# A change to a kernel

A Trainium2 kernel in Tile. Each change is traced through the code before it is run; then its result is given, and at the end why.

## The inputs

From the reference program:

~~~python
D_MODEL = 1024
BATCH = 1
SEQ = 1024
DEPTH = 1
N_META = 16
CONV_WIDTH = 3
D_CONV = D_MODEL
CONV_GROUPS = 16
SB_HEAD_DIM = 64
SB_HEADS = 16
D_ATTN = SB_HEADS * SB_HEAD_DIM
N_BRANCH = 2
D_IN = 3 * D_CONV + 3 * D_ATTN + N_BRANCH * D_MODEL
D_FF = 2816
Q_BLOCK = 128
RMS_EPS = 1e-6
kernel_name = "hybrid_shortconv_stickbreaking_convffn_block"
_drawn_inputs = setup_inputs
def setup_inputs(seed: int = 0) -> dict:
    key = jax.random.key(seed)
    ks = jax.random.split(key, 16)
    f32 = jnp.float32
    def normal(k, shape, scale):
        return jax.random.normal(k, shape, f32) * scale
    def gain(k):
        return 1.0 + normal(k, (DEPTH, D_MODEL), 0.05)
    return {
        "x": normal(ks[0], (BATCH, SEQ, D_MODEL), 1.0),
        "meta_tokens": normal(ks[1], (N_META, D_MODEL), 1.0),
        "g_pre_mix": gain(ks[2]),
        "w_in": normal(ks[3], (DEPTH, D_MODEL, D_IN), D_MODEL ** -0.5),
        "conv_w_mix": normal(ks[4], (DEPTH, CONV_WIDTH, D_CONV), CONV_WIDTH ** -0.5),
        "w_proj_conv": normal(ks[5], (DEPTH, D_CONV, D_MODEL), D_CONV ** -0.5),
        "w_proj_attn": normal(ks[6], (DEPTH, D_ATTN, D_MODEL), D_ATTN ** -0.5),
        "b_gate": normal(ks[7], (DEPTH, N_BRANCH, D_MODEL), 0.02),
        "w_out": normal(ks[8], (DEPTH, D_MODEL, D_MODEL), D_MODEL ** -0.5),
        "g_post_mix": gain(ks[9]),
        "g_pre_ffn": gain(ks[10]),
        "w_up_gate": normal(ks[11], (DEPTH, D_MODEL, 2 * D_FF), D_MODEL ** -0.5),
        "conv_w_ffn": normal(ks[12], (DEPTH, CONV_WIDTH, D_FF), CONV_WIDTH ** -0.5),
        "w_down": normal(ks[13], (DEPTH, D_FF, D_MODEL), D_FF ** -0.5),
        "g_post_ffn": gain(ks[14]),
    }
def setup_inputs(seed=0):
    import zlib
    import numpy as np
    out = dict(_drawn_inputs(seed))
    spreads = {}
    factors = {'b_gate': 8.0}
    for name, (base, spread) in spreads.items():
        noise = np.random.default_rng([zlib.crc32(name.encode()), seed]).standard_normal(out[name].shape)
        drawn = base * np.exp(spread * noise) if base else spread * noise
        out[name] = __import__('jax').numpy.asarray(drawn.astype(out[name].dtype))
    for name, factor in factors.items():
        out[name] = (out[name] * factor).astype(out[name].dtype)
    return out
~~~

## The kernel

This version passes the check below.

~~~python
from contextlib import ExitStack
import concourse.bass as bass
import concourse.tile as tile
from concourse import mybir
from concourse.masks import make_identity
from concourse._compat import with_exitstack
F32 = mybir.dt.float32
F32R = mybir.dt.float32r
AF = mybir.ActivationFunctionType
ALU = mybir.AluOpType
PSUM = bass.MemoryType.PSUM
P = 128
D = 1024
KB = D // P
NMETA = 16
T0 = 14
NT = 1040
NQ = NT - T0
CH = NQ // 3
QB = CH // 3
NPAIR = 8
DFF = 2816
NFF = DFF // P
EPS = 1e-6
HALF = [(0, 258), (258, 256)]
NJ = 514
KEYS = [(0, P)] + [(P + QB * i, QB) for i in range(8)]
@with_exitstack
def block_kernel(ctx, tc, x, meta_tokens, g_pre_mix, w_in, channels, w_proj_conv,
                 w_proj_attn, w_out, g_post_mix, g_pre_ffn, w_up_gate, w_down,
                 g_post_ffn, out):
    nc = tc.nc
    def pool(name, bufs=1, side="left", space=None):
        kw = dict(name=name, bufs=bufs, reuse_waits="tile")
        if space is not None:
            kw["space"] = space
        else:
            kw["side"] = side
        return tc.tile_pool(**kw)
    const = ctx.enter_context(pool("const"))
    wpool = ctx.enter_context(pool("weights", 2, "right"))
    ident = const.tile([P, P], F32, name="ident")
    make_identity(nc, ident)
    par = const.tile([P, 40], F32, name="par")
    o_d = tc.dram_tile([D, NQ], F32, name="o_d")
    y_d = tc.dram_tile([D, NQ], F32, name="y_d")
    gc_d = tc.dram_tile([D, NQ], F32, name="gc_d")
    ga_d = tc.dram_tile([D, NQ], F32, name="ga_d")
    m_d = tc.dram_tile([D, NQ], F32, name="m_d")
    mm_d = tc.dram_tile([7, P, KB * QB], F32, name="mm_d")
    act_d = tc.dram_tile([DFF, D], F32, name="act_d")
    h_d = tc.dram_tile([NQ, D], F32, name="h_d")
    def split(hi, lo, src, lo_engine=None):
        nc.scalar.copy(hi, src)
        (lo_engine or nc.vector).tensor_tensor(lo, src, hi.bitcast(F32), op=ALU.subtract)
    def rstd_of(small, ssq, n):
        v = small.tile([P, 1], F32, name="v", tag="v")
        s = small.tile([P, 1], F32, name="s", tag="s")
        t = small.tile([P, 1], F32, name="t", tag="t")
        v, s, t, ssq = v[:n], s[:n], t[:n], ssq[:n]
        nc.vector.tensor_scalar(v, ssq, 1.0 / D, EPS, op0=ALU.mult, op1=ALU.add)
        nc.scalar.activation(s, v, AF.Sqrt)
        nc.vector.reciprocal(s, s)
        nc.vector.scalar_tensor_tensor(t, s, v, s, op0=ALU.mult, op1=ALU.mult)
        nc.vector.tensor_scalar(t, t, -0.5, 1.5, op0=ALU.mult, op1=ALU.add)
        nc.vector.tensor_tensor(s, s, t, op=ALU.mult)
        return s
    class Dense:
        def __init__(self, pspool, items):
            self.ps = pspool
            self.items = items
            self.raw, self.hl = {}, {}
            self.i, self.gen, self.total, self.later = 0, None, 0, []
        def defer(self, n, fn):
            self.later.append((self.total + n, fn))
        def flush(self, limit=None):
            while self.later and (limit is None or self.later[0][0] <= limit):
                self.later.pop(0)[1]()
        def load(self, i):
            if i < len(self.items) and i not in self.raw and i not in self.hl:
                w = self.items[i][0]
                raw = wpool.tile([P, D], F32, name="raw", tag="raw")
                nc.sync.dma_start(raw, w)
                self.raw[i] = raw
        def prep(self, i):
            if i < len(self.items) and i not in self.hl:
                self.load(i)
                raw = self.raw.pop(i)
                hi = wpool.tile([P, D], F32R, name="whi", tag="whi")
                lo = wpool.tile([P, D], F32R, name="wlo", tag="wlo")
                nc.scalar.copy(hi, raw)
                for a in range(0, D, 256):
                    c = slice(a, a + 256)
                    nc.gpsimd.tensor_tensor(lo[:, c], raw[:, c], hi[:, c].bitcast(F32),
                                            op=ALU.subtract)
                self.hl[i] = (hi, lo)
        def run(self, i):
            self.prep(i)
            self.prep(i + 1)
            self.load(i + 2)
            w, src, chunks, evac = self.items[i]
            hi, lo = self.hl[i]
            for ci, (a, n) in enumerate(chunks):
                ps = self.ps.tile([P, 512], F32, name="mm", tag="mm")[:, :n]
                for kb in range(KB):
                    wh = hi[:, kb * P:(kb + 1) * P]
                    wl = lo[:, kb * P:(kb + 1) * P]
                    xh, xl = src(kb, a, n)
                    nc.tensor.matmul(ps, wh, xh, start=(kb == 0), stop=False)
                    nc.tensor.matmul(ps, wh, xl, start=False, stop=False)
                    nc.tensor.matmul(ps, wl, xh, start=False, stop=(kb == KB - 1))
                    if kb < KB - 1:
                        yield
                evac(ci, a, n, ps)
                yield
            del self.hl[i]
        def chunk(self):
            return [self.step() for _ in range(8)][-1]
        def step(self):
            while self.i < len(self.items):
                if self.gen is None:
                    self.gen = self.run(self.i)
                try:
                    next(self.gen)
                    self.total += 1
                    self.flush(self.total)
                    return True
                except StopIteration:
                    self.gen = None
                    self.i += 1
            return False
        def until(self, i):
            while self.i < i and self.step():
                pass
            self.flush()
    def col_block(w, c):
        return w[c]
    psA = ctx.enter_context(ExitStack())
    ps_mm = psA.enter_context(pool("ps_mm", 3, space=PSUM))
    ps_z = psA.enter_context(pool("ps_z", 2, space=PSUM))
    ps_tp = psA.enter_context(pool("ps_tp", 2, space=PSUM))
    ps_av = psA.enter_context(pool("ps_av", 1, space=PSUM))
    xnt_ctx = ctx.enter_context(ExitStack())
    xnt_pool = xnt_ctx.enter_context(pool("xnt"))
    xnT = xnt_pool.tile([P, 2, KB, NT], F32R, name="xnT")
    upper = xnt_pool.tile([QB, NT], F32, name="upper")
    nc.gpsimd.memset(upper, 0.0)
    nc.gpsimd.affine_select(out=upper[:, NT - QB:], in_=upper[:, NT - QB:], pattern=[[-1, QB]],
                            compare_op=ALU.is_gt, fill=1.0, base=0, channel_multiplier=1)
    def to_features(dst_hi, dst_lo, src, n, pp):
        for j in range(2):
            tp = pp.tile([P, 512], F32, name="tp", tag="tp")
            for k in range(4):
                kb = 4 * j + k
                nc.tensor.transpose(tp[:, k * P:k * P + n], src[:n, kb * P:(kb + 1) * P],
                                    ident[:n, :n])
            tv = tp.rearrange("p (k n) -> p k n", k=4)[:, :, :n]
            split(dst_hi[:, 4 * j:4 * j + 4], dst_lo[:, 4 * j:4 * j + 4], tv)
    at_ctx = ctx.enter_context(ExitStack())
    heads = at_ctx.enter_context(pool("heads", 3, "right"))
    work = at_ctx.enter_context(pool("work", 2, "right"))
    def w_mix(k, b):
        return par[:, k * 8 + b:k * 8 + b + 1]
    def bias_gate(k, b):
        return par[:, 24 + k * 8 + b:24 + k * 8 + b + 1]
    def w_ffn(k, b):
        return par_ffn[:, k * NFF + b:k * NFF + b + 1]
    def conv3(dst, src, n, wt):
        nc.scalar.activation(dst, src[:, 2:2 + n], AF.Copy, scale=wt(2))
        nc.vector.scalar_tensor_tensor(dst, src[:, 1:1 + n], wt(1), dst, op0=ALU.mult, op1=ALU.add)
        nc.vector.scalar_tensor_tensor(dst, src[:, 0:n], wt(0), dst, op0=ALU.mult, op1=ALU.add)
    def src_x(kb, a, n):
        return xnT[:, 0, kb, a:a + n], xnT[:, 1, kb, a:a + n]
    CH_Q = [(T0, CH), (T0 + CH, CH), (T0 + 2 * CH, CH)]
    CH_C = [(T0 - 2, CH + 2), (T0 + CH, CH), (T0 + 2 * CH, CH)]
    CH_K = [(0, T0 + CH), (T0 + CH, CH), (T0 + 2 * CH, CH)]
    QH, QL, KK, V = {}, {}, {}, {}
    def item_q(p):
        def evac(ci, a, n, ps):
            if ci == 0:
                QH[p] = [heads.tile([P, NQ], F32R, name="qh", tag="qh") for _ in range(2)]
                QL[p] = [heads.tile([P, NQ], F32R, name="ql", tag="ql") for _ in range(2)]
                for h in range(2):
                    z0 = 64 * (1 - h)
                    nc.gpsimd.memset(QL[p][h][z0:z0 + 64, :].bitcast(F32), 0.0)
            c = slice(a - T0, a - T0 + n)
            for h in range(2):
                own, other = slice(64 * h, 64 * h + 64), slice(64 - 64 * h, 128 - 64 * h)
                hi, lo = QH[p][h], QL[p][h]
                nc.scalar.copy(hi[own, c], ps[own])
                nc.vector.tensor_copy(hi[other, c], ps[own])
                nc.vector.tensor_tensor(lo[own, c], ps[own], hi[own, c].bitcast(F32), op=ALU.subtract)
        return (col_block(w_in, 24 + p), src_x, CH_Q, evac)
    def item_k(p):
        def evac(ci, a, n, ps):
            if ci == 0:
                KK[p] = [heads.tile([P, NT], F32R, name="kk", tag="kk") for _ in range(2)]
            c = slice(a, a + n)
            for h in range(2):
                own, other = slice(64 * h, 64 * h + 64), slice(64 - 64 * h, 128 - 64 * h)
                k = KK[p][h]
                nc.scalar.copy(k[own, c], ps[own])
                nc.vector.tensor_tensor(k[other, c], ps[own], k[own, c].bitcast(F32), op=ALU.subtract)
        return (col_block(w_in, 32 + p), src_x, CH_K, evac)
    def item_v(p):
        st = {}
        def evac(ci, a, n, ps):
            if ci == 0:
                st["vt"] = work.tile([P, NT], F32, name="vt", tag="wk", bufs=4)
            vt = st["vt"]
            nc.scalar.copy(vt[:, a:a + n], ps)
            if ci < 2:
                return
            vv = heads.tile([P, 9, 2, P], F32R, name="vv", tag="vv", bufs=2)
            V[p] = vv
            def tokens(k0, kn, m):
                tp = ps_tp.tile([P, 512], F32, name="tp", tag="tp")
                for k in range(kn):
                    s0 = KEYS[k0 + k][0]
                    nc.tensor.transpose(tp[:m, k * P:(k + 1) * P], vt[:, s0:s0 + m], ident)
                tv = tp[:m, :kn * P].rearrange("p (k h d) -> p k h d", k=kn, h=2)
                split(vv[:m, k0:k0 + kn, :, 0:64], vv[:m, k0:k0 + kn, :, 64:128], tv)
            dense.defer(1, lambda: tokens(0, 4, P))
            dense.defer(2, lambda: tokens(4, 4, P))
            dense.defer(3, lambda: tokens(8, 1, QB))
        return (col_block(w_in, 40 + p), src_x, CH_K, evac)
    def items_conv(cb):
        st = {}
        def evac_c(ci, a, n, ps):
            if ci == 0:
                st["c"] = work.tile([P, NT], F32, name="cc", tag="wk", bufs=4)
            nc.scalar.copy(st["c"][:, a - 12:a - 12 + n], ps)
        def evac_h(ci, a, n, ps):
            c = st["c"][:, a - 12:a - 12 + n]
            nc.vector.tensor_tensor(c, c, ps, op=ALU.mult)
            if ci == 2:
                st["y"] = work.tile([P, NT], F32, name="yy", tag="wk", bufs=4)
                conv3(st["y"][:, :NQ], st["c"], NQ, lambda k: w_mix(k, cb))
        def evac_b(ci, a, n, ps):
            y = st["y"][:, a - T0:a - T0 + n]
            nc.vector.tensor_tensor(y, y, ps, op=ALU.mult)
            if ci == 2:
                nc.sync.dma_start(y_d[cb * P:(cb + 1) * P, :], st["y"][:, :NQ])
        return [(col_block(w_in, 8 + cb), src_x, CH_C, evac_c),
                (col_block(w_in, 16 + cb), src_x, CH_C, evac_h),
                (col_block(w_in, cb), src_x, CH_Q, evac_b)]
    def item_gate(which, ob):
        st = {}
        def evac(ci, a, n, ps):
            if ci == 0:
                st["g"] = gate_pool().tile([P, NT], F32, name="gt", tag="wk", bufs=gp["n"])
            g = st["g"]
            nc.scalar.activation(g[:, a - T0:a - T0 + n], ps, AF.Sigmoid, bias=bias_gate(which, ob))
            if ci == 2:
                nc.sync.dma_start((gc_d, ga_d)[which][ob * P:(ob + 1) * P, :], g[:, :NQ])
        return (col_block(w_in, 48 + 8 * which + ob), src_x, CH_Q, evac)
    gp = {"p": work, "n": 4}
    def gate_pool():
        return gp["p"]
    COST1, COST2 = (726.0, 1752.0, 2778.0), (1000.0, 1900.0, 2800.0)
    def stage1(p, h, g):
        res = []
        qh, ql, kk = QH[p][h], QL[p][h], KK[p][h]
        for b in range(3 * g, 3 * g + 3):
            nk = P + QB * b
            q0 = QB * b
            fl = work.tile([P, NT], F32, name="fl", tag="fl")[:QB]
            be = work.tile([P, NT], F32, name="be", tag="be", bufs=6)[:QB]
            nch = -(-nk // 512)
            wch = 2 * (-(-nk // (2 * nch)))
            c0 = 0
            while c0 < nk:
                n = min(wch, nk - c0)
                z = ps_z.tile([P, 512], F32, name="z", tag="z")[:QB, :n]
                nc.tensor.matmul(z, qh[:, q0:q0 + QB], kk[:, c0:c0 + n], start=True, stop=False)
                nc.tensor.matmul(z, ql[:, q0:q0 + QB], kk[:, c0:c0 + n], start=False, stop=True)
                nc.scalar.activation(fl[:, c0:c0 + n], z, AF.Sigmoid, scale=-0.125)
                nc.scalar.activation(be[:, c0:c0 + n], z, AF.Sigmoid, scale=0.125)
                c0 += n
                if late:
                    late.pop(0)()
                if c0 < nk:
                    yield n
            def weights(fl=fl, be=be, nk=nk):
                nc.vector.tensor_tensor_scan(fl[:, :nk][:, ::-1], fl[:, :nk][:, ::-1],
                                             upper[:, NT - nk:][:, ::-1], 1.0,
                                             op0=ALU.mult, op1=ALU.max)
                w = -(-(nk - 1) // (-(-nk // 384)))
                for a in range(0, nk - 1, w):
                    e = min(a + w, nk - 1)
                    nc.gpsimd.tensor_tensor(be[:, a:e], be[:, a:e], fl[:, a + 1:e + 1],
                                            op=ALU.mult)
                nc.gpsimd.affine_select(out=be[:, nk - QB:nk], in_=be[:, nk - QB:nk],
                                        pattern=[[-1, QB]], compare_op=ALU.is_gt, fill=0.0,
                                        base=0, channel_multiplier=1)
            late.append(weights)
            res.append((be, nk))
            if len(res) == 3:
                units[(p, h, g)] = res
            yield n
    def stage2(p, h, g):
        blocks = units.pop((p, h, g))
        vv = V[p]
        nkb = 3 * g + 3
        av = ps_av.tile([P, 512], F32, name="av", tag="av")[:, :CH]
        pend = []
        def products(kb, n, off, ah, al):
            w = vv[:n, kb, h, :]
            nc.tensor.matmul(av[:, off:], w, ah[:n, off:], start=(kb == 0), stop=False)
            nc.tensor.matmul(av[:, off:], w, al[:n, off:], start=False, stop=(kb == nkb - 1))
        unit = COST2[g] / (nkb + 3)
        for kb in range(nkb):
            k0, n = KEYS[kb]
            js = [j for j in range(3) if blocks[j][1] > k0]
            off = QB * js[0]
            tp = ps_tp.tile([P, 512], F32, name="tp", tag="tp")
            for j in js:
                nc.tensor.transpose(tp[:n, QB * j:QB * (j + 1)], blocks[j][0][:, k0:k0 + n],
                                    ident[:QB, :QB])
            ah = work.tile([P, CH], F32R, name="ah", tag="ah", bufs=4)
            al = work.tile([P, CH], F32R, name="al", tag="al", bufs=4)
            split(ah[:n, off:], al[:n, off:], tp[:n, off:CH])
            pend.append((kb, n, off, ah, al))
            if len(pend) > 2:
                products(*pend.pop(0))
            yield unit
        while pend:
            products(*pend.pop(0))
            yield unit
        if (h, g) == (0, 0):
            OT[p] = work.tile([P, NT], F32, name="ot", tag="wk", bufs=4)
        ot = OT[p]
        a, b = (0, 64) if h == 0 else (64, 0)
        o = ot[a:a + 64, CH * g:CH * (g + 1)]
        nc.scalar.copy(o, av[b:b + 64])
        nc.vector.tensor_tensor(o, av[a:a + 64], o, op=ALU.add)
        if (h, g) == (1, 2):
            nc.sync.dma_start(o_d[p * P:(p + 1) * P, :], ot[:, :NQ])
        yield unit
    units, OT, late = {}, {}, []
    gate_items = [item_gate(1, ob) for ob in range(8)] + [item_gate(0, ob) for ob in range(8)]
    n_gate = [1, 1, 1, 1, 1, 1, 1, 4]
    items, marks = [], []
    items += [item_v(0), item_q(0), item_k(0)]
    gi = 0
    for p in range(NPAIR):
        items += items_conv(p)
        for _ in range(n_gate[p]):
            items.append(gate_items[gi])
            gi += 1
        if p + 1 < NPAIR:
            items += [item_v(p + 1), item_q(p + 1), item_k(p + 1)]
        marks.append(len(items))
    items += gate_items[gi:]
    n_gates = len(items)
    dense = Dense(ps_mm, items)
    def start_items(x_block):
        gens = [dense.run(0), dense.run(1)]
        def chunk(i, n):
            for _ in range(n):
                next(gens[i], None)
        for c in range(3):
            for b in range(3):
                x_block(3 * c + b)
                if c > 0 and b < 2:
                    chunk(b, 8)
        chunk(0, 9)
        chunk(1, 9)
    with ExitStack() as p0:
        small = p0.enter_context(pool("p0s", 2, "right"))
        gb = work.tile([P, NT], F32, name="gb", tag="wk", bufs=4)[:, :D]
        junk = work.tile([P, NT], F32, name="junk", tag="wk", bufs=4)[:, :D]
        warm = small.tile([P, 1], F32, name="warm", tag="v")
        nc.vector.memset(warm, 1.0)
        nc.scalar.activation(warm, warm, AF.Sqrt)
        xts = {}
        def x_load(b):
            n = P if b < 8 else 16
            xt = work.tile([P, NT], F32, name="xt", tag="be", bufs=6)[:, :D]
            if b == 0:
                nc.sync.dma_start(xt[:NMETA, :], meta_tokens)
                nc.sync.dma_start(xt[NMETA:, :], x[:P - NMETA, :])
            elif b < 9:
                nc.sync.dma_start(xt[:n, :], x[P * b - NMETA:P * b - NMETA + n, :])
            xts[b] = xt
        def x_block(b):
            if b + 3 < 9:
                x_load(b + 3)
            n = P if b < 8 else 16
            xt = xts[b]
            xn = work.tile([P, NT], F32, name="xn", tag="fl")[:, :D]
            ssq = small.tile([P, 1], F32, name="ssq", tag="ssq")
            nc.scalar.activation((xn if b < 2 else junk)[:n], xt[:n], AF.Square, accum_out=ssq[:n])
            r = rstd_of(small, ssq, n)
            nc.vector.scalar_tensor_tensor(xn[:n], xt[:n], r, gb[:n], op0=ALU.mult, op1=ALU.mult)
            to_features(xnT[:, 0, :, b * P:b * P + n], xnT[:, 1, :, b * P:b * P + n], xn, n, ps_tp)
        x_load(0)
        nc.sync.dma_start(gb, g_pre_mix.partition_broadcast(P))
        x_load(1)
        x_load(2)
        dense.load(0)
        dense.load(1)
        nc.sync.dma_start(par, channels[:, :40])
        start_items(x_block)
    dense.i, dense.total = 2, 48
    dense.until(3)
    LAG = 2500.0
    units_in_order = [(p, h, g) for p in range(NPAIR) for h in range(2) for g in range(3)]
    cost1, cost2 = COST1, COST2
    total1, total2 = 16 * sum(cost1), 16 * sum(cost2)
    pair1 = 2 * sum(cost1)
    def stream1():
        for u in units_in_order:
            for c in stage1(*u):
                yield c, u
    def stream2():
        for u in units_in_order:
            for c in stage2(*u):
                yield c, u
    s1, s2 = stream1(), stream2()
    done1, done2, n1, n2 = 0.0, 0.0, 0, 0
    ends1, t = [], 0.0
    for u in units_in_order:
        t += cost1[u[2]]
        ends1.append(t)
    ends2, t = [], 0.0
    for u in units_in_order:
        t += cost2[u[2]]
        ends2.append(t)
    cur, credit = 0, 0.0
    ratio = 1.0 + total2 / total1
    while True:
        pick2 = done2 / total2 <= done1 / total1
        if n2 < len(ends1) and done1 < min(ends1[n2] + LAG, total1):
            pick2 = False
        if n1 >= len(ends1) or n1 >= n2 + 2:
            pick2 = True
        got = next(s2 if pick2 else s1, None)
        if got is None:
            break
        cost = got[0]
        if cur < NPAIR:
            left = max((pair1 * (cur + 1) - done1) * ratio, cost)
            credit += cost * (24 * marks[cur] - dense.total) / left
            while credit >= 1.0 and dense.i < marks[cur]:
                dense.step()
                credit -= 1.0
        else:
            dense.step()
        if pick2:
            done2 += cost
            while n2 < len(ends2) and done2 >= ends2[n2] - 0.5:
                n2 += 1
        else:
            done1 += cost
            while n1 < len(ends1) and done1 >= ends1[n1] - 0.5:
                n1 += 1
            if n1 >= len(ends1):
                late.pop(0)()
            if cur < NPAIR and done1 >= pair1 * (cur + 1) - 0.5:
                dense.until(marks[cur])
                cur, credit = cur + 1, 0.0
    at_ctx.close()
    slots_abc = ctx.enter_context(ExitStack())
    slotA = slots_abc.enter_context(pool("slotA", 1, "right"))
    slotB = slots_abc.enter_context(pool("slotB", 1, "right"))
    slotC = slots_abc.enter_context(pool("slotC", 1, "right"))
    s_ctx = ctx.enter_context(ExitStack())
    sw = s_ctx.enter_context(pool("sw", 2, "right"))
    gp["p"], gp["n"] = sw, 2
    def slot_tile(pl, name):
        return pl.tile([P, 2, KB, CH], F32R, name=name, tag="t")
    def load_split(tiles, src_d, kb):
        raw = sw.tile([P, NT], F32, name="ld", tag="ld")
        nc.sync.dma_start(raw[:, :NQ], src_d[kb * P:(kb + 1) * P, :])
        for c in range(3):
            split(tiles[c][:, 0, kb, :], tiles[c][:, 1, kb, :], raw[:, c * CH:(c + 1) * CH])
    yT = [slot_tile(pl, "yT") for pl in (slotA, slotB, slotC)]
    k = 0
    for _ in range(3 * (n_gates - dense.i)):
        if k < 8:
            load_split(yT, y_d, k)
            k += 1
        dense.chunk()
    while k < 8:
        load_split(yT, y_d, k)
        k += 1
    xnt_ctx.close()
    m_ctx = ctx.enter_context(ExitStack())
    mpool = m_ctx.enter_context(pool("mblk", 2))
    slots_de = ctx.enter_context(ExitStack())
    slotD = slots_de.enter_context(pool("slotD"))
    slotE = slots_de.enter_context(pool("slotE"))
    slotF = slots_de.enter_context(pool("slotF"))
    oT = [slot_tile(pl, "oT") for pl in (slotD, slotE, slotF)]
    CH3 = [(0, CH), (CH, CH), (2 * CH, CH)]
    def src_of(tiles):
        def src(kb, a, n):
            c = a // CH
            t, o = tiles[c], a - c * CH
            return t[:, 0, kb, o:o + n], t[:, 1, kb, o:o + n]
        return src
    def item_pc(ob):
        st = {}
        def evac(ci, a, n, ps):
            if ci == 0:
                st["g"] = sw.tile([P, NT], F32, name="gcl", tag="wk")
                nc.sync.dma_start(st["g"][:, :NQ], gc_d[ob * P:(ob + 1) * P, :])
            g = st["g"]
            nc.vector.tensor_tensor(g[:, a:a + n], g[:, a:a + n], ps, op=ALU.mult)
            if ci == 2:
                nc.sync.dma_start(m_d[ob * P:(ob + 1) * P, :], g[:, :NQ])
        return (col_block(w_proj_conv, ob), src_of(yT), CH3, evac)
    mb = {}
    def m_tile(b):
        mb[b] = mpool.tile([P, 2, KB, QB], F32R, name="mb", tag="mb")
        return mb[b]
    def item_pa(ob):
        st = {}
        def evac(ci, a, n, ps):
            if ci == 0:
                st["g"] = sw.tile([P, NT], F32, name="gal", tag="wk")
                st["m"] = sw.tile([P, NT], F32, name="ml", tag="ld")
                nc.sync.dma_start(st["g"][:, :NQ], ga_d[ob * P:(ob + 1) * P, :])
                nc.sync.dma_start(st["m"][:, :NQ], m_d[ob * P:(ob + 1) * P, :])
            g, m = st["g"][:, a:a + n], st["m"][:, a:a + n]
            nc.vector.tensor_tensor(g, g, ps, op=ALU.mult)
            nc.gpsimd.tensor_tensor(g, g, m, op=ALU.add)
            if ci == 0:
                for b in range(2):
                    t = mb.get(b)
                    if t is None:
                        t = m_tile(b)
                    split(t[:, 0, ob, :], t[:, 1, ob, :], g[:, b * QB:(b + 1) * QB])
            if ci == 2:
                gv = st["g"][:, 2 * QB:NQ].rearrange("p (b n) -> p b n", n=QB)
                nc.sync.dma_start(mm_d[:, :, ob * QB:(ob + 1) * QB].rearrange("b p n -> p b n"), gv)
        return (col_block(w_proj_attn, ob), src_of(oT), CH3, evac)
    items += [item_pc(ob) for ob in range(8)] + [item_pa(ob) for ob in range(8)]
    k = 0
    for _ in range(24):
        dense.chunk()
        if k < 8:
            load_split(oT, o_d, k)
            k += 1
    w_o = [slot_tile(pl, "w_o") for pl in (slotA, slotB, slotC)]
    wo_raw = {}
    def load_wo(i):
        wo_raw[i] = wpool.tile([P, D], F32, name="raw", tag="raw")
        nc.sync.dma_start(wo_raw[i], w_out[i])
    def split_wo(i):
        rv = wo_raw.pop(i).rearrange("p (k n) -> p k n", k=KB)
        for c in range(3):
            a, e = max(i * P, c * CH), min((i + 1) * P, (c + 1) * CH, D)
            if a < e:
                o = slice(a - c * CH, e - c * CH)
                split(w_o[c][:, 0, :, o], w_o[c][:, 1, :, o], rv[:, :, a - i * P:e - i * P], nc.gpsimd)
    for i in range(24):
        if i % 3 == 0:
            load_wo(i // 3)
        dense.chunk()
        if i % 3 == 1:
            split_wo(i // 3)
    s_ctx.close()
    slots_de.close()
    psA.close()
    psB = ctx.enter_context(ExitStack())
    ps_mm2 = psB.enter_context(pool("ps_mm2", 3, space=PSUM))
    ps_tp2 = psB.enter_context(pool("ps_tp2", 2, space=PSUM))
    ps_o = psB.enter_context(pool("ps_o", 3, space=PSUM))
    x_ctx = ctx.enter_context(ExitStack())
    xr_pools = [x_ctx.enter_context(pool(f"xr{c}")) for c in range(2)]
    xr = [pl.tile([P, KB, 2 * n], F32, name="xr", tag="t") for pl, (_, n) in zip(xr_pools, HALF)]
    nc.gpsimd.memset(xr[1][:, :, NQ - 2 * HALF[0][1]:], 0.0)
    early = x_ctx.enter_context(pool("early"))
    ops = {name: early.tile([P, 2, 4, NJ], F32R, name=f"op{name}") for name in ("B11", "T1")}
    par_ffn = early.tile([P, 66], F32, name="par_ffn")
    nc.sync.dma_start(par_ffn, channels[:, 40:])
    o_ctx = ctx.enter_context(ExitStack())
    osml = o_ctx.enter_context(pool("osml", 4))
    ow = o_ctx.enter_context(pool("ow"))
    xvs = [pl.tile([P, D], F32, name=f"xv{i}") for i, pl in enumerate((early, ow))]
    rws = [pl.tile([P, D], F32, name=f"row{i}") for i, pl in enumerate((early, ow))]
    tmp0 = ow.tile([P, 512], F32, name="tmp0")
    g_pre2 = ow.tile([P, D], F32, name="g_pre2")
    g_post = ow.tile([P, D], F32, name="g_post")
    nc.sync.dma_start(g_post, g_post_mix.partition_broadcast(P))
    nc.sync.dma_start(g_pre2, g_pre_ffn.partition_broadcast(P))
    rows = {}
    def load_m(b):
        if b in mb or b > 8:
            return
        raw = mpool.tile([P, D], F32, name="mraw", tag="mraw")[:, :KB * QB]
        raw = raw.rearrange("p (k n) -> p k n", k=KB)
        nc.sync.dma_start(raw, mm_d[b - 2].rearrange("p (k n) -> p k n", k=KB))
        t = m_tile(b)
        split(t[:, 0], t[:, 1], raw, nc.gpsimd if b > 5 else nc.vector)
    def out_products(b, c):
        n = min(CH, D - c * CH)
        ps = ps_o.tile([P, 512], F32, name="po", tag="po")[:QB, :n]
        m = mb[b]
        for kb in range(KB):
            mh, ml = m[:, 0, kb, :], m[:, 1, kb, :]
            wh, wl = w_o[c][:, 0, kb, :n], w_o[c][:, 1, kb, :n]
            nc.tensor.matmul(ps, mh, wh, start=(kb == 0), stop=False)
            nc.tensor.matmul(ps, ml, wh, start=False, stop=False)
            nc.tensor.matmul(ps, mh, wl, start=False, stop=(kb == KB - 1))
        return ps
    def out_evac(b, c, ps, ssq):
        cs = slice(c * CH, min(c * CH + CH, D))
        nc.scalar.activation(rows[b][:QB, cs], ps, AF.Square, accum_out=ssq[:QB, c:c + 1])
        nc.vector.tensor_tensor(rows[b][:QB, cs], ps, g_post[:QB, cs], op=ALU.mult)
    def load_x(b):
        t, xv = b * QB, xvs[b % 2][:QB]
        if b == 0:
            nc.scalar.dma_start(xv[0:2], meta_tokens[T0:NMETA, :])
            nc.scalar.dma_start(xv[2:], x[0:QB - 2, :])
        else:
            nc.scalar.dma_start(xv, x[t - 2:t - 2 + QB, :])
    def post_block(b, ssq, between=(lambda: None, lambda: None)):
        t = b * QB
        h = rows[b][:QB]
        xv = xvs[b % 2][:QB]
        s0 = osml.tile([P, 1], F32, name="s0", tag="s0")
        nc.vector.reduce_sum(s0[:QB], ssq[:QB], axis=mybir.AxisListType.X)
        r = rstd_of(osml, s0, QB)
        between[0]()
        nc.vector.scalar_tensor_tensor(h, h, r, xv, op0=ALU.mult, op1=ALU.add)
        nc.scalar.dma_start(h_d[t:t + QB, :], h)
        s2 = osml.tile([P, 1], F32, name="s2", tag="s2")
        nc.scalar.activation(xv, h, AF.Square, accum_out=s2[:QB])
        between[1]()
        r2 = rstd_of(osml, s2, QB)
        nc.vector.scalar_tensor_tensor(xv, h, r2, g_pre2[:QB], op0=ALU.mult, op1=ALU.mult)
        def transposed():
            for j in range(2):
                tp = ps_tp2.tile([P, 512], F32, name="tp", tag="tp")
                for k in range(4):
                    kb = 4 * j + k
                    nc.tensor.transpose(tp[:, k * P:k * P + QB], xv[:, kb * P:(kb + 1) * P],
                                        ident[:QB, :QB])
                tv = tp.rearrange("p (k n) -> p k n", k=4)
                cut = 2 * HALF[0][1]
                for c, (lo, hi) in enumerate(((0, cut), (cut, NQ))):
                    a, e = max(t, lo), min(t + QB, hi)
                    if a < e:
                        dst = xr[c][:, 4 * j:4 * j + 4, a - lo:e - lo]
                        src = tv[:, :, a - t:e - t]
                        if j == 0:
                            nc.scalar.copy(dst, src)
                        else:
                            nc.vector.tensor_copy(dst, src)
        to_transpose.append(transposed)
    def quarter(r, which):
        a, e = r
        c = 0 if e <= HALF[0][1] else 1
        a, e = a - HALF[c][0], e - HALF[c][0]
        v = xr[c].rearrange("p k (j two) -> p k j two", two=2)[:, :, a:e]
        return {"E1": v[:, 0:4, :, 0], "O1": v[:, 0:4, :, 1],
                "E2": v[:, 4:8, :, 0], "O2": v[:, 4:8, :, 1]}[which]
    def op_split(name, r, which, engine):
        t = ops[name][:, :, :, r[0]:r[1]]
        split(t[:, 0], t[:, 1], quarter(r, which), engine)
    def sub(engine, out, a, b):
        engine.tensor_tensor(out, a, b, op=ALU.subtract)
    def x_t1(r):
        sub(nc.vector, quarter(r, "O1"), quarter(r, "O1"), quarter(r, "E1"))
    def x_t2(r):
        sub(nc.vector, quarter(r, "O1"), quarter(r, "O2"), quarter(r, "O1"))
    def x_t3(r):
        sub(nc.vector, quarter(r, "E1"), quarter(r, "O1"), quarter(r, "E1"))
    def x_t4(r):
        sub(nc.vector, quarter(r, "E2"), quarter(r, "E2"), quarter(r, "O1"))
    R0 = HALF[0]
    R1, R2 = (258, 399), (399, NJ)
    RL = (258, NJ)
    ring_at, ring_pool = [0], {}
    RING = ["wlo", "whi", "wlo", "whi", "mraw", "mraw", "ap", "ap"]
    def ring_tile():
        tag = RING[ring_at[0] % len(RING)]
        ring_at[0] += 1
        pl = {"wlo": wpool, "whi": wpool, "mraw": mpool}.get(tag) or ring_pool["ap"]
        return pl.tile([P, 2, 512], F32R, name="a_op", tag=tag)
    pairs = [(base + 2 * p, base + 2 * p + 1) for p in range(NFF // 2) for base in (0, NFF)]
    raws, a_ops = {}, {}
    def load_pair(i):
        if i < len(pairs):
            raws[i] = []
            for o in pairs[i]:
                raw = wpool.tile([P, D], F32, name="raw", tag="raw")
                nc.sync.dma_start(raw, w_up_gate[o])
                raws[i].append(raw)
    def prep_pair(i):
        if i >= len(pairs):
            return
        r1, r2 = raws.pop(i)
        a11, a12, a21, a22 = r1[:, :512], r1[:, 512:], r2[:, :512], r2[:, 512:]
        got = a_ops[i] = {}
        if i == 0:
            tmp_s = tmp0
        else:
            tmp_s = shared.get("tmp")
            if tmp_s is None:
                tmp_s = shared["tmp"] = mpool.tile([P, 512], F32, name="tmp_s", tag="mb")
        def keep(name, src):
            t = ring_tile()
            split(t[:, 0], t[:, 1], src, nc.gpsimd)
            got[name] = t
        keep("A11", a11)
        nc.vector.tensor_tensor(tmp_s, a21, a22, op=ALU.add)
        yield
        keep("S1", tmp_s)
        sub(nc.vector, a21, a11, a21)
        sub(nc.vector, a11, tmp_s, a11)
        yield
        keep("S2", a11)
        yield
        keep("A12", a12)
        sub(nc.vector, a12, a12, a11)
        yield
        keep("S3", a21)
        yield
        keep("S4", a12)
        yield
        keep("A22", a22)
        load_pair(i + 1)
        yield
    def products(i, j0, n, bank, evac):
        a_of = a_ops[i]
        def mm(ps, a, b, start, stop):
            wt, xt = a_of[a], ops[b]
            for kb in range(4):
                k = slice(kb * P, (kb + 1) * P)
                xh, xl = xt[:, 0, kb, j0:j0 + n], xt[:, 1, kb, j0:j0 + n]
                nc.tensor.matmul(ps, wt[:, 0, k], xh, start=start and kb == 0, stop=False,
                                 skip_group_check=True)
                nc.tensor.matmul(ps, wt[:, 0, k], xl, start=False, stop=False,
                                 skip_group_check=True)
                nc.tensor.matmul(ps, wt[:, 1, k], xh, start=False, stop=stop and kb == 3,
                                 skip_group_check=True)
        b1, b3 = bank()[:, :n], bank()[:, :n]
        mm(b1, "A11", "B11", True, True)
        nc.scalar.copy(snap()[0][:, :n], b1)
        yield
        mm(b3, "S1", "T1", True, True)
        nc.scalar.copy(snap()[1][:, :n], b3)
        yield
        mm(b1, "S2", "T2", False, True)
        nc.scalar.copy(snap()[2][:, :n], b1)
        yield
        b2 = bank()[:, :n]
        mm(b2, "A12", "B21", True, True)
        evac(0, 0, b2, snap()[0][:, :n])
        yield
        mm(b1, "S3", "T3", False, True)
        evac(1, 1, b1, snap()[1][:, :n])
        yield
        mm(b3, "S4", "B22", False, True)
        evac(0, 1, b3, snap()[2][:, :n])
        yield
        mm(b1, "A22", "T4", False, True)
        evac(1, 0, b1, None)
        yield
    shared = {}
    def snap():
        if "s" not in shared:
            t = mpool.tile([P, 3, 512], F32, name="snap", tag="mb")
            shared["s"] = [t[:, k] for k in range(3)]
        return shared["s"]
    def work():
        if "u" not in shared:
            t = xr_pools[0].tile([P, KB, 2 * HALF[0][1]], F32, name="owork", tag="t")
            t = t.rearrange("p k n -> p (k n)")
            shared["u"] = [t[:, 0:NQ], t[:, NQ:2 * NQ]]
            shared["cv"] = [t[:, 2 * NQ:2 * NQ + D], t[:, 2 * NQ + D:2 * NQ + 2 * D]]
        return shared
    def evac_u(j0, n):
        m = min(n, NQ // 2 - j0)
        def evac(o, par, ps, s):
            u = work()["u"][o].rearrange("p (j two) -> p j two", two=2)[:, j0:j0 + m, par]
            if s is None:
                nc.scalar.copy(u, ps[:, :m])
            else:
                nc.vector.tensor_tensor(u, ps[:, :m], s[:, :m], op=ALU.add)
        return evac
    def evac_g(p):
        left = {0: 2, 1: 2}
        def evac(o, par, ps, s):
            cv = shared["cv"][o]
            v = cv.rearrange("p (j two) -> p j two", two=2)[:, :, par]
            if s is None:
                nc.vector.tensor_tensor(v, v, ps, op=ALU.mult)
            else:
                nc.vector.tensor_tensor(s, ps, s, op=ALU.add)
                nc.gpsimd.tensor_tensor(v, v, s, op=ALU.mult)
            left[o] -= 1
            if not left[o]:
                fb = 2 * p + o
                nc.sync.dma_start(act_d[fb * P:(fb + 1) * P, :], cv)
        return evac
    to_transpose = []
    prep0 = prep_pair(0)
    def ahead(b, c):
        if (b, c) == (0, 2):
            load_pair(0)
        elif 1 < b < 6 and c == 1:
            next(prep0)
        elif b == 6:
            if c == 1:
                op_split("B11", R0, "E1", nc.gpsimd)
                x_t1(R0)
            elif c == 2:
                op_split("T1", R0, "O1", nc.vector)
        elif b == 7:
            if c == 1:
                x_t2(R0)
            elif c == 2:
                x_t3(R0)
                next(prep0)
        elif b == 8:
            if c == 0:
                next(prep0)
            elif c == 1:
                op_split("B11", R1, "E1", nc.vector)
                x_t1(R1)
    late_ctx = ExitStack()
    for b in range(9):
        load_m(b + 1)
        rows[b] = rws[b % 2]
        sums = osml.tile([P, 3], F32, name="sums", tag="sums")
        for c in range(3):
            ps = out_products(b, c)
            if (b, c) == (8, 2):
                slots_abc.close()
                ring_pool["ap"] = ctx.enter_context(pool("ap", 2, "right"))
                ctx.enter_context(late_ctx)
                late = late_ctx.enter_context(pool("late", 1, "right"))
                for name in ("T3", "B21", "T2"):
                    ops[name] = late.tile([P, 2, 4, NJ], F32R, name=f"op{name}")
                op_split("T2", R0, "O1", nc.vector)
                op_split("B21", R0, "E2", nc.vector)
                x_t4(R0)
            out_evac(b, c, ps, sums)
            if c == 0 and len(to_transpose) > 1:
                to_transpose.pop(0)()
            if c == 0:
                load_x(b)
            ahead(b, c)
        if b == 8:
            t3, e1 = ops["T3"][:, :, :, R0[0]:R0[1]], quarter(R0, "E1")
            post_block(b, sums, (lambda: nc.scalar.copy(t3[:, 0], e1),
                                 lambda: sub(nc.vector, t3[:, 1], e1, t3[:, 0].bitcast(F32))))
        else:
            post_block(b, sums)
    def bank_of(pl, tag):
        return lambda: pl.tile([P, 512], F32, name="st", tag=tag)
    for k, _ in enumerate(products(0, *HALF[0], bank_of(ps_mm2, "mm"), evac_u(*HALF[0]))):
        if k == 0:
            next(prep0)
        elif k == 1:
            to_transpose.pop(0)()
            o_ctx.close()
            late2 = late_ctx.enter_context(pool("late2", 1, "right"))
            for name in ("T4", "B22"):
                ops[name] = late2.tile([P, 2, 4, NJ], F32R, name=f"op{name}")
        elif k == 2:
            op_split("B22", R0, "O2", nc.vector)
            op_split("T4", R0, "E2", nc.vector)
            op_split("T1", R1, "O1", nc.vector)
        elif k == 5:
            to_transpose.pop(0)()
            op_split("B11", R2, "E1", nc.vector)
            x_t1(R2)
            op_split("T1", R2, "O1", nc.vector)
            x_t2(RL)
            op_split("T2", RL, "O1", nc.vector)
            op_split("B21", RL, "E2", nc.vector)
            x_t3(RL)
            op_split("T3", RL, "E1", nc.vector)
            op_split("B22", RL, "O2", nc.gpsimd)
            x_t4(RL)
            op_split("T4", RL, "E2", nc.vector)
    for _ in prep0:
        pass
    prep = prep_pair(1)
    for k, _ in enumerate(products(0, *HALF[1], bank_of(ps_o, "po"), evac_u(*HALF[1]))):
        if k % 2:
            next(prep, None)
    psB.close()
    psC = ctx.enter_context(ExitStack())
    ps_st = psC.enter_context(pool("ps_st", 8, space=PSUM))
    bank = bank_of(ps_st, "st")
    def conv_gelu(p):
        for o in range(2):
            cv = shared["cv"][o]
            conv3(cv, shared["u"][o], D, lambda k: w_ffn(k, 2 * p + o))
            nc.scalar.activation(cv, cv, AF.Gelu_apprx_tanh)
    down_raw, down_ops = {}, {}
    def load_down(kind, fb, tile):
        nc.sync.dma_start(tile, (act_d if kind == "a" else w_down)[fb * P:(fb + 1) * P, :])
        down_raw[kind, fb] = tile
    def split_down(kind, fb, alloc, engine):
        hi, lo = alloc(), alloc()
        split(hi, lo, down_raw.pop((kind, fb)), engine)
        down_ops[kind, fb] = (hi, lo)
    def ring_flat():
        return ring_tile().rearrange("p a n -> p (a n)")
    FIRST = [(kind, fb) for fb in range(2) for kind in ("a", "w")]
    def prep_down_first():
        t = xr_pools[1].tile([P, KB, 2 * HALF[1][1]], F32, name="araw0", tag="t")
        t = t.rearrange("p k n -> p (k n)")
        for k in range(2):
            load_down("a", k, t[:, k * D:(k + 1) * D])
            load_down("w", k, wpool.tile([P, D], F32, name="raw", tag="raw"))
        yield
        for kind, fb in FIRST:
            split_down(kind, fb, ring_flat, nc.gpsimd)
            yield
    last_pair = len(pairs) - 1
    for i in range(1, len(pairs)):
        p, gate = divmod(i, 2)
        if gate:
            conv_gelu(p)
            sets = [products(i, 1, 512, bank, evac_g(p))]
        else:
            sets = [products(i, j0, n, bank, evac_u(j0, n)) for j0, n in HALF]
        for _ in prep:
            pass
        prep = prep_pair(i + 1) if i < last_pair else prep_down_first()
        for si, st in enumerate(sets):
            for k, _ in enumerate(st):
                if gate or (7 * si + k) % 2:
                    next(prep, None)
    late_ctx.close()
    x_ctx.close()
    dw = ctx.enter_context(pool("down"))
    fsml = ctx.enter_context(pool("fsml", 4))
    accs = [dw.tile([P, D], F32, name=f"acc{i}") for i in range(8)]
    def down_tile():
        return dw.tile([P, D], F32R, name="dt", tag="dt", bufs=16)
    g_post2 = dw.tile([P, D], F32, name="g_post2")
    hbs, ssqs = [], {}
    def load_h(tb):
        if tb < 8:
            hb = dw.tile([P, D], F32, name="hb", tag="hb", bufs=3)
            nc.sync.dma_start(hb, h_d[2 + tb * P:2 + (tb + 1) * P, :])
            hbs.append(hb)
    groups = [[2 * g, 2 * g + 1] for g in range(9)] + [[18, 19, 20, 21]]
    def prep_down(fbs, alloc=down_tile):
        todo = [(kind, fb) for fb in fbs for kind in ("a", "w")]
        ahead = 0
        def load_next():
            kind, fb = todo[ahead]
            if kind == "a":
                tile = dw.tile([P, D], F32, name="araw", tag="araw", bufs=2)
            else:
                tile = wpool.tile([P, D], F32, name="raw", tag="raw")
            load_down(kind, fb, tile)
        for k, (kind, fb) in enumerate(todo):
            while ahead < min(len(todo), k + 4):
                load_next()
                ahead += 1
            if k == 0:
                yield
            split_down(kind, fb, alloc, nc.gpsimd)
            yield
    def prep_last(gi):
        yield from prep_down(groups[gi + 1])
        yield from prep_down(groups[-1][2:], ring_flat)
    for gi, fbs in enumerate(groups):
        last = gi == len(groups) - 1
        for _ in prep:
            pass
        if last:
            prep = iter(())
        elif gi == len(groups) - 3:
            prep = prep_last(gi)
        else:
            prep = prep_down(groups[gi + 1][:2])
        if gi == len(groups) - 2:
            nc.sync.dma_start(g_post2, g_post_ffn.partition_broadcast(P))
        if last:
            for tb in range(2):
                load_h(tb)
        for tb in range(8):
            if last:
                ssqs[tb] = fsml.tile([P, 2], F32, name="fs", tag="fs")
                load_h(tb + 2)
            for hf in range(2):
                ps = bank()
                c = slice(hf * 512, (hf + 1) * 512)
                for j, fb in enumerate(fbs):
                    (ah, al), (wh, wl) = down_ops["a", fb], down_ops["w", fb]
                    th, tl = ah[:, tb * P:(tb + 1) * P], al[:, tb * P:(tb + 1) * P]
                    nc.tensor.matmul(ps, th, wh[:, c], start=(j == 0), stop=False)
                    nc.tensor.matmul(ps, tl, wh[:, c], start=False, stop=False)
                    nc.tensor.matmul(ps, th, wl[:, c], start=False, stop=(j == len(fbs) - 1))
                a = accs[tb][:, c]
                if gi == 0:
                    nc.vector.tensor_copy(a, ps)
                else:
                    nc.vector.tensor_tensor(a, a, ps, op=ALU.add)
                if last:
                    sq = dw.tile([P, 512], F32, name="sq", tag="sq", bufs=2)
                    nc.scalar.activation(sq, a, AF.Square, accum_out=ssqs[tb][:, hf:hf + 1])
                    eng = nc.vector if (tb == 7 and hf) else nc.gpsimd
                    eng.tensor_tensor(a, a, g_post2[:, c], op=ALU.mult)
            next(prep, None)
            if last:
                a, hb, s0 = accs[tb], hbs[tb], ssqs[tb]
                nc.vector.tensor_tensor(s0[:, 0:1], s0[:, 0:1], s0[:, 1:2], op=ALU.add)
                r = rstd_of(fsml, s0[:, 0:1], P)
                for hf in range(2):
                    c = slice(hf * 512, (hf + 1) * 512)
                    nc.vector.scalar_tensor_tensor(a[:, c], a[:, c], r, hb[:, c],
                                                   op0=ALU.mult, op1=ALU.add)
                    (nc.sync if hf else nc.scalar).dma_start(out[tb * P:(tb + 1) * P, c], a[:, c])
    in_program_order(tc, nc)
def in_program_order(tc, nc, engines=("PE",)):
    last = {}
    for ins in list(nc.cur_bb.bb.instructions):
        name = ins.engine.name
        if name not in engines or "DMA" in type(ins).__name__.upper():
            continue
        if name in last:
            tc.add_manual_dep(ins, last[name].name,
                              mybir.DependencyInfo(mybir.DependencyClass.NoSync,
                                                   mybir.DependencyReason.DATA),
                              reason="program order")
        last[name] = ins
_OUTS = [((1024, 1024), "float32")]
def _blocks(w):
    import numpy as np
    k, n = w.shape
    return np.ascontiguousarray(
        w.reshape(k // P, P, n // P, P).transpose(2, 1, 0, 3).reshape(n // P, P, k))
def _layout(inputs):
    import numpy as np
    a = {name: np.asarray(v) for name, v in inputs.items()}
    a = {name: v if name == "meta_tokens" else v[0] for name, v in a.items()}
    rows = [a[name].reshape(-1, P) for name in ("conv_w_mix", "b_gate", "conv_w_ffn")]
    return {
        "x": a["x"],
        "meta_tokens": a["meta_tokens"],
        "g_pre_mix": a["g_pre_mix"],
        "w_in": _blocks(a["w_in"]),
        "channels": np.concatenate(rows, axis=0).T,
        "w_proj_conv": _blocks(a["w_proj_conv"]),
        "w_proj_attn": _blocks(a["w_proj_attn"]),
        "w_out": _blocks(a["w_out"]),
        "g_post_mix": a["g_post_mix"],
        "g_pre_ffn": a["g_pre_ffn"],
        "w_up_gate": _blocks(a["w_up_gate"]),
        "w_down": a["w_down"],
        "g_post_ffn": a["g_post_ffn"],
    }
def kernel(**inputs):
    import numpy as _np
    import concourse.bacc as _bacc
    import concourse.tile as _tile
    from concourse import mybir as _mybir
    from concourse.bass_utils import run_bass_kernel_spmd as _run
    nc = _bacc.Bacc("TRN2", target_bir_lowering=False, num_devices=1)
    arrays, args = {}, []
    for name, a in _layout(inputs).items():
        a = _np.ascontiguousarray(a)
        arrays[f"in_{name}_dram"] = a
        args.append(nc.dram_tensor(f"in_{name}_dram", a.shape, _mybir.dt.from_np(a.dtype), kind="ExternalInput").ap())
    for i, (shape, dtype) in enumerate(_OUTS):
        dt = _mybir.dt.from_np(_np.dtype(dtype))
        args.append(nc.dram_tensor(f"out_{i}_dram", shape, dt, kind="ExternalOutput").ap())
    with _tile.TileContext(nc) as tc:
        block_kernel(tc, *args)
    r = _run(nc, [arrays], core_ids=[0])
    return _np.asarray(r.results[0]["out_0_dram"]).reshape(1, 1024, 1024)
~~~

## The check

Each version is built for the chip and then run in the instruction-level simulator with its race detector on. The run must end, and the outputs must be finite and agree with the reference within bounds. A version can fail by a data race, a semaphore race, a deadlock, NaN or inf, wrong values, a read of memory that it has not written, or a refusal by the build. The simulator fills memory that was never written with NaN and refuses most reads of bytes that still belong to an earlier tile. Tile gives a tile its slot at its first write; tiles of one tag take their slots in the order in which the code first writes them, while other ready work may be reordered; a deadlock over slots is found when the kernel is built. The race detector takes semaphore waits and drains, with what follows from them, as order. Queue order serves between TensorE's matmuls and transposes, except in the row-tile case below; on another engine it does not order a compute instruction's write after an earlier compute instruction's read, whatever the distance. It also counts as data races, when nothing orders them, two engines on one PSUM bank and 32-partition quadrant, reads included; two matmuls from different row tiles of one tiling mode into one bank and quadrant; and two Pool instructions in which different Q7 cores both read or both write the same 16 partitions, the cores being counted from each operand's start partition. A wait on an engine's compute instruction covers its earlier compute instructions. Most reads of SBUF or PSUM bytes last written under another tensor's name are refused, padding included.

## Change 1, to the kernel above

~~~diff
--- before.py
+++ after.py
@@ -403,6 +403,7 @@
         nc.sync.dma_start(par, channels[:, :40])
         start_items(x_block)
     dense.i, dense.total = 2, 48
+    first = len(nc.cur_bb.bb.instructions)
     dense.until(3)
     LAG = 2500.0
     units_in_order = [(p, h, g) for p in range(NPAIR) for h in range(2) for g in range(3)]
@@ -1015,10 +1016,10 @@
                     nc.vector.scalar_tensor_tensor(a[:, c], a[:, c], r, hb[:, c],
                                                    op0=ALU.mult, op1=ALU.add)
                     (nc.sync if hf else nc.scalar).dma_start(out[tb * P:(tb + 1) * P, c], a[:, c])
-    in_program_order(tc, nc)
-def in_program_order(tc, nc, engines=("PE",)):
+    in_program_order(tc, nc, first)
+def in_program_order(tc, nc, first, engines=("PE",)):
     last = {}
-    for ins in list(nc.cur_bb.bb.instructions):
+    for ins in list(nc.cur_bb.bb.instructions)[first:]:
         name = ins.engine.name
         if name not in engines or "DMA" in type(ins).__name__.upper():
             continue
~~~

### Trace

1. The diff, hunk by hunk.
 - Hunk 1: `first = len(nc.cur_bb.bb.instructions)`, taken after the prologue (`start_items`) and before `dense.until(3)`. It emits nothing and touches no buffer, bank or tag.
 - Hunk 2: the call passes `first`, the function gains a parameter, and the loop walks `list(...)[first:]`. The manual PE edges now begin at the first PE instruction after the mark. The affected instructions are the prologue's PE work: transposes into `ps_tp` (2 slots), and the matmuls of items 0 and 1 into `ps_mm` (3 slots).

2. Names and index. `first` is bound once in `block_kernel`; `FIRST` is a different name. `in_program_order` has one caller, which passes `(tc, nc, first)`, so `engines` keeps its default. The kernel has no runtime loop or `If`, and the same `nc.cur_bb.bb.instructions` is listed at the end, before the context exits and schedules. A prefix length is therefore a valid cut. Instruction objects before the cut stay untouched.

3. What the lost edges did. They are `NoSync`: order on one queue, no semaphore. No wait is removed with them. Dependencies through tiles (write then read, read then write, write then write) come from the access history and stay.

4. Can an accumulation group be reordered? Item 0, chunk 0: 8 kb times 3 = 24 matmuls into one `mm` tile, `start=(kb == 0)` only on the first, `stop` on the last. Each writes the same bytes as the one before, so the write-after-write dependencies keep all 24 in order. Then `evac` reads the tile, after all of them. Closed.

5. Can another group clear its bits? The Trainium skill's PSUM page says a `first_mm` clears bits over the whole bank in the written quadrants. Each `mm` tile is 128 x 512 fp32 = 2 KiB, a full bank, and so is each `tp`. Items 0 and 1 may now interleave, but in different banks. Within a `tp`, four transposes write columns 0, 128, 256 and 384; nothing accumulates there. Closed.

6. Row tiles. For b = 8, `n = 16`: `src[:16]` and `ident[:16, :16]` start at partition 0, as do the 128-row transposes and matmuls. No two start in different row positions, so no pair from different row tiles of one mode shares a bank. A reused `tp` waits for the `split` readers of the earlier one. Closed.

7. Operands. Matmuls of chunk 0 read `xnT` columns 14..355 (q) or 0..355 (v), written by blocks 0 to 2. Chunk 2 reads 698..1039, including columns 1024..1039 from block 8. Without the chain, is a matmul able to pass its transposes? It waits for the `split` writes to `xnT`, and these wait for the transposes. Closed.

8. Slots. Trips of `start_items`: c = 1 gives (v,0), (q,0); c = 2 gives (v,1), (q,1); the last calls give (v,2), (q,2): six `mm` tiles over 3 slots, first written in that order. `run(1)` calls `prep(2)`, whose third `whi` needs item 0's slot (2 bufs), and item 0's last matmuls are traced later. Is that a cycle? Only item 2 reads that `whi`, and item 2 begins after the mark; the copy simply waits for item 0. Before the change the same wait lay beside a longer chain.

9. Can fewer edges lead a greedy schedule into a slot deadlock? Within a tag, tiles take slots in code order, so a later tile cannot steal the slot an earlier one waits for. A step that is ready stays ready whatever else runs. Every step reachable with the edges is then reachable without them. Closed for `mm`, `tp`, `wk`, `whi`, `wlo`, `raw`.

10. The seam. The first chained PE instruction is item 2's kb = 0 matmul, now with no edge to the prologue. It needs `whi` of item 2, hence item 0 finished, and an `mm` tile after (q,2) has its own. It may sit among (q,2)'s later matmuls, in another bank. The deferred `tokens` transposes read `vt` after its copies and take `tp` slots after block 8's. Stage 1 reads `QH`, `QL` and `KK` through dependencies. Closed.

11. Weighing. No access loses a semaphore, no arithmetic changes, and slots keep their order. The riskiest new freedom is interleaving of items 0, 1 and 2 in `ps_mm`; `ps = self.ps.tile([P, 512], F32, name="mm", tag="mm")`, one bank per group, closes it. The forecast is a pass, with only the timing of the prologue likely to move.

Verdict before the run: it passes the check (chance of passing: 91 in 100).

### Result

The version passed the check.

## Why change 1 passed

A near version deadlocked:

~~~text
DeadlockException: Deadlock detected!
Tile raw_592 (needed by I-593, InstDMACopy from kernel.py::83) is waiting for a slot of tag 'raw' (without tag= or offset=, a tile's tag is its name) of pool 'weights' (bufs=2); all of that tag's slots are held by raw_255, raw_320.
Tile whi_313 (needed by I-315, InstTensorCopy from kernel.py::91) is waiting for a slot of tag 'whi' (without tag= or offset=, a tile's tag is its name) of pool 'weights' (bufs=2); all of that tag's slots are held by whi_241, whi_248.
If the tiles on a line above must be live at the same time, raise bufs= for their tag or give some of them another tag.
  line 1072, in kernel: with _tile.TileContext(nc) as tc:
~~~

From that version to this one:

~~~diff
--- before.py
+++ after.py
@@ -404,4 +404,5 @@
         start_items(x_block)
     dense.i, dense.total = 2, 48
+    first = len(nc.cur_bb.bb.instructions)
     dense.until(3)
     LAG = 2500.0
@@ -1016,8 +1017,8 @@
                                                    op0=ALU.mult, op1=ALU.add)
                     (nc.sync if hf else nc.scalar).dma_start(out[tb * P:(tb + 1) * P, c], a[:, c])
-    in_program_order(tc, nc)
-def in_program_order(tc, nc, engines=("PE", "Activation", "DVE", "Pool")):
+    in_program_order(tc, nc, first)
+def in_program_order(tc, nc, first, engines=("PE",)):
     last = {}
-    for ins in list(nc.cur_bb.bb.instructions):
+    for ins in list(nc.cur_bb.bb.instructions)[first:]:
         name = ins.engine.name
         if name not in engines or "DMA" in type(ins).__name__.upper():
~~~

The place nearest to breaking is the `whi` rotation in the prologue. `run(0)` prepares items 0 and 1, filling both `whi` slots. `run(1)` calls `prep(2)`, whose `nc.scalar.copy(hi, raw)` needs item 0's slot. That slot is freed only after item 0's last matmuls, which need `xnT` columns 698 to 1039. The ScalarE copies in `split` that write them are traced later, in the blocks after `x_block(4)`.

The near version chained `"Activation"` in program order from the first instruction. Those later copies then had to follow `I-315`, which waited for `whi_313` while `whi_241` and `whi_248` (likely items 0 and 1) held both slots. This closes the cycle, a rule that follows from the code and the message. `raw_592` (likely item 4) is probably a consequence: `raw_255` and `raw_320` (likely items 2 and 3) cannot be consumed.

Here `engines=("PE",)` leaves ScalarE free to run the later copies first. The cut at `first` also takes the whole prologue out of the chain. The kernel before the change passed with PE chained from the start, so the tuple alone suffices; the cut with all four engines was not run.

Dropping the PE edges in the prologue loses no wait, since they are `NoSync`; each group's matmuls write one tile and keep their tracked order, and each `mm` tile fills its own bank.

On a chip. No chip run of this version is shown, and a pass in the simulator leaves that open.

The trace in hindsight. The forecast was right. Step 8 found the decisive place, and step 9 argued that removing edges cannot create the cycle. Step 8 did not name what keeps it open: ScalarE is not chained, so the `split` copies of later blocks may pass the waiting `whi` copy.

Step 8 is false in "item 2 begins after the mark": `prep(2)` runs inside `run(1)`, before the mark, with one ScalarE copy that writes this `whi` and four Pool subtractions that read it. Only item 2's matmuls come after it.

The counts hold: 24 matmuls per group, six `mm` tiles over 3 slots, columns 14 to 355 and 698 to 1039. The pass settles, for the build and the simulator, the doubts over the seam and slot order.

To carry over. When program-order edges are added or cut for an engine, check whether an instruction waiting for a tile slot is thereby placed ahead of same-engine instructions that the slot's present holder needs before its last reader can run.
